# A change to a kernel

A Trainium2 kernel in raw Bass. Each change is traced through the code before it is run; then its result is given, and at the end why.

## The inputs

From the reference program:

~~~python
D_MODEL = 2048
BATCH = 1
SEQ = 256
DEPTH = 1
ATTN_WIDTH = D_MODEL // 2
ATTN_HEAD_DIM = 128
N_ATTN_HEADS = ATTN_WIDTH // ATTN_HEAD_DIM
SSM_WIDTH = D_MODEL - ATTN_WIDTH
SSM_HEAD_DIM = 64
N_SSM_HEADS = SSM_WIDTH // SSM_HEAD_DIM
N_SSM_GROUPS = 2
SSM_HEADS_PER_GROUP = N_SSM_HEADS // N_SSM_GROUPS
D_STATE = 128
SSM_CONV = 4
SSM_CHUNK = 256
SSM_CONV_CH = SSM_WIDTH + 2 * N_SSM_GROUPS * D_STATE
MOBA_BLOCK = 256
MOBA_TOPK = 3
MOBA_Q_CHUNK = 32
REL_BUCKETS = 32
REL_MAX_DIST = 128
FFN_DIM = 5632
FFN_CONV = 3
IN_COLS = 3 * ATTN_WIDTH + 2 * SSM_WIDTH + 2 * N_SSM_GROUPS * D_STATE + N_SSM_HEADS
EPS = 1e-6
GRID_W = 64
MEM_LEN = 256
NA_HEADS = 8
NA_HEAD_DIM = 128
NA_WIDTH = NA_HEADS * NA_HEAD_DIM
NA_ROWS_MAX = 8
NA_COLS = 16
MLA_HEADS = 8
MLA_Q_RANK = 512
MLA_KV_RANK = 256
MLA_NOPE_DIM = 128
MLA_ROPE_DIM = 64
MLA_V_DIM = 128
MLA_QK_DIM = MLA_NOPE_DIM + MLA_ROPE_DIM
MLA_WIDTH = MLA_HEADS * MLA_V_DIM
ROPE_THETA = 10000.0
Q_BLOCK = 128
X_HEADS = 4
def setup_inputs(seed=0):
    out = dict(first_inputs(seed))
    for name, value in second_inputs(seed + 1).items():
        if name != "x":
            out[name + "_2"] = value
    return out
def setup_inputs(seed=0):
    import zlib
    import numpy as np
    out = dict(_drawn_inputs(seed))
    spreads = {}
    factors = {'norm_mix_g': 2.761,
     'conv_ssm_b': 8.0,
     'd_skip': 4.111,
     'ssm_norm_g': 3.47,
     'norm_ffn_g': 3.278,
     'conv_ffn_b': 8.0,
     'ln_mix_2': 2.926,
     'q_norm_2': 8.0,
     'kv_norm_2': 4.916,
     'na_out_norm_2': 5.122,
     'mla_out_norm_2': 5.479,
     'ln_mem_2': 8.0,
     'mem_norm_2': 8.0,
     'ln_ffn_2': 5.037,
     'final_norm_2': 2.789}
    for name, (base, spread) in spreads.items():
        noise = np.random.default_rng([zlib.crc32(name.encode()), seed]).standard_normal(out[name].shape)
        drawn = base * np.exp(spread * noise) if base else spread * noise
        out[name] = __import__('jax').numpy.asarray(drawn.astype(out[name].dtype))
    for name, factor in factors.items():
        out[name] = (out[name] * factor).astype(out[name].dtype)
    return out
~~~

## The kernel

This version passes the check below. Parts that the changes do not touch are left out, as marked.

~~~python
from contextlib import ExitStack
import numpy as np
import concourse.bass as bass
from concourse import mybir
F32 = mybir.dt.float32
F32R = mybir.dt.float32r
I32 = mybir.dt.int32
ALU = mybir.AluOpType
ACT = mybir.ActivationFunctionType
AX_X = mybir.AxisListType.X
P = 128
D = 2048
S = 256
# ... lines 14 to 26 left out
GRID = 64
STREAM = [("xk", 16), ("xv", 16), ("xs", 8), ("dt", 1), ("bz", 12), ("qkv", 24), ("wb", 8), ("wa", 8), ("up", 88), ("down", 44),
# ... lines 29 to 35 left out
H0 = {k: 2 * v for k, v in T0.items()}
GROUPS = [("msum", 1), ("xk", 4), ("xv", 4), ("xs", 2), ("dt", 1), ("bz", 3), ("qkv", 6), ("wb", 4), ("wa", 4), ("up", 22), ("down", 2),
          ("win2", 8), ("uq", 3), ("rot", 1), ("ukv", 4), ("wa2", 4),
          ("wb2", 4), ("xq", 4), ("xo", 4), ("gu", 22), ("down2", 2)]
G0, _g = {}, 0
for _name, _n in GROUPS:
    G0[_name] = _g
# ... lines 43 to 46 left out
ADA_AT, ADA_TURN, ADA_LAST, ADA_SEM = [], [], [], []
_count, _user, _n = [0] * 5, [None] * 5, 0
for _end, _places in ADA_RINGS:
# ... lines 50 to 52 left out
        ADA_AT.append(_places[_i])
        ADA_TURN.append(_count[_i])
        ADA_LAST.append(_user[_i])
        ADA_SEM.append(_i)
        _user[_i] = _n + _k
# ... lines 58 to 67 stand in the diff
    _v += _n
NVEC = _v
CONST = [("tri", 256), ("after", 128), ("ident", 128), ("cos", 256), ("sin", 256), ("rot", 128), ("fold", 32)]
C0, _c = {}, 0
for _name, _n in CONST:
# ... lines 73 to 79 stand in the diff
    AL0[_name], TMP0[_name] = _a, _t
    _a += _n
    _t += _n * _ring
def al_before(name):
    return AL0[name]
def moba_at(u):
    return AL0["moba"] + u if u < 2 else AL0["moba2"] + u - 2
def tmp_before(name):
    return TMP0[name]
K0 = {"mem": 0, "mix": 4, "ffn": 8, "lnmix": 12, "qkv": 20}
NORM = {_n: _i + 1 for _i, _n in enumerate(["mem", "mix", "mixs", "moba", "ffn", "lnmix", "qkv", "na", "mla"])}
# ... lines 91 to 113 left out
def block_program(nc, stream, ada, xT, memT, vecs, consts, onehot, relb, rpb_dram, fin_row, out, rel_small,
                  rel_dram, k_dram, v_dram):
    ctx = ExitStack()
    with ctx:
        def sb(name, shape, dt=F32):
            return ctx.enter_context(nc.sbuf_tensor(name, shape, dt))
        def sem(name):
            return ctx.enter_context(nc.semaphore(name))
# ... lines 122 to 126 left out
        a_hi, a_lo = a_both[:, :, 0, :], a_both[:, :, 1, :]
# ... lines 128 to 135 left out
        vec = sb("vec", [P, NVEC])
# ... lines 137 to 143 left out
        def region(r, chunks=8, at=0):
            a = r * 2048 + at * S
            return arena[:, a:a + chunks * S].rearrange("p (c t) -> p c t", t=S)
# ... lines 147 to 156 left out
        tab_hot, tab_rel = arena[0:32, 6144:6656], arena[0:32, 6656:6664]
# ... lines 158 to 166 left out
        ps = ctx.enter_context(nc.psum_tensor("ps", [P, 8, 512], F32))
        tab_row = stage_v[0:8, 0:REL]
        dt_row = stage_v[0:16, REL:REL + S]
        def xtok(t, lo, n):
            half, at = lo // 512, lo % 512
            return stage_v[:, lo:lo + n] if t == 0 else v_r[:, half, 512 + at:512 + at + n]
        scratch = arena[:, 14336:15360]
        row_a, row_b, row_c = rstd[:, 0:S], rstd[:, S:2 * S], rstd[:, 2 * S:3 * S]
        def part(k):
            return stage_v[:, k * S:(k + 1) * S]
        def part2(k):
# ... lines 178 to 183 stand in the diff
            return small[:, 40 + 4 * i + t:41 + 4 * i + t]
        tok_v, tok_u = small[:, 16:18], small[:, 18:20]
        TOKENS = {"na": small[:, 20:22], "mla": small[:, 22:24], "lnmem": small[:, 24:26], "lnffn": small[:, 40:42]}
        def token(name, t):
            return TOKENS[name][:, t:t + 1]
# ... lines 189 to 192 left out
        def staging(k):
            at = k % 2 * 1024
            s = arena[:, 12288 + at:13312 + at] if k < 4 else work[:, at:at + 1024]
# ... lines 196 to 200 left out
        def tmp_of(k):
            return tmp[:, k % 2, :].rearrange("p (c t) -> p c t", t=S)
        def head_gain(h):
            return col("na_g", h) if h < 8 else col("mla_g", h - 8)
# ... lines 205 to 210 left out
        def operand_at(name, n):
            return 8 if name == "down" and n == 2 else n % 2 * 4
        def ada_part(p):
            return ps[:, 4 + 2 * p:6 + 2 * p, :].rearrange("p b n -> p (b n)")
# ... lines 215 to 220 stand in the diff
        ada_landed = [sem(f"ada_landed{i}") for i in range(5)]
        hi_ready, lo_ready = sem("hi_ready"), sem("lo_ready")
        half_used = sem("half_used")
        evac = [sem("evac0"), sem("evac1")]
        evac_b = sem("evac_b")
        ones_ready = sem("ones_ready")
# ... lines 227 to 229 left out
        tmp_ready, ah_ready, al_ready = sem("tmp_ready"), sem("ah_ready"), sem("al_ready")
        hid_ready, hs_ready, hl_ready = sem("hid_ready"), sem("hs_ready"), sem("hl_ready")
        silu_ready, tap_ready = sem("silu_ready"), sem("tap_ready")
        scr_stored, rel_landed = sem("scr_stored"), sem("rel_landed")
        rel_ps, rel_row = sem("rel_ps"), sem("rel_row")
# ... lines 235 to 241 left out
        c_ready = sem("c_ready")
# ... lines 243 to 264 left out
        def col(name, i=0, n=1):
            return vec[:, V0[name] + i:V0[name] + i + n]
        def const(name, a=0, b=None):
            width = dict(CONST)[name]
            return con[:, C0[name] + a:C0[name] + (width if b is None else b)]
        def acc(G):
            return ps[:, 2 * (G % 2):2 * (G % 2) + 2, :].rearrange("p b (c t) -> p (b c) t", t=S)
# ... lines 272 to 281 left out
        def ada_slot(n):
            at = ADA_AT[n] - 15360
            return arena[:, ADA_AT[n]:ADA_AT[n] + 1024] if at < 0 else work[:, 3072 + at:4096 + at]
        def head_out(u, chunks):
            if chunks == 1:
                return ps[:, 6 + u % 2:7 + u % 2, 0:S]
            return acc(u)[:, 0:chunks, :]
# ... lines 289 to 298 left out
        def _(sp):
            def stream_tile(t, first=False, i=None, step=4):
                if not first:
                    sp.wait_ge(lo_ready, 2 * t - 2 * RAW + 2 if i is None else i * 2 * step + (2 * t - 2 * RAW + 2))
                sp.dma_start(raw[:, t % RAW], stream[t if i is None else i * step + t])\
                  .then_inc(raw_landed[t % RAW], 16)
            def ada_row(n):
                if ADA_LAST[n] is not None:
# ... lines 307 to 311 left out
                if ADA_AT[n] == 15360 and n < ADA_Q + 4:
                    sp.wait_ge(al_ready, al_before("mix") + 4)
                if n == ADA_X:
                    sp.wait_ge(r_ready, NORM["mixs"])
# ... lines 316 to 349 left out
            with sp.Fori(0, 8) as g:
                for s in range(8):
                    stream_tile(101 + s, i=g, step=8)
# ... lines 353 to 384 left out
        def _(pool):
            pool.memset(ones[:, :], 1.0).then_inc(ones_ready, 1)
            def low_part(h, i=None):
                pool.wait_ge(hi_ready, h + 1 if i is None else i * 8 + (h + 1))
                pool.tensor_tensor(w_lo[:, h % SLOTS], raw_half(h), w_hi[:, h % SLOTS].bitcast(F32),
                                   ALU.subtract).then_inc(lo_ready, 1)
# ... lines 391 to 396 left out
        def _(act):
            def hi(h, base):
                n = base if h is None else h + base
                tile_slot = (base // 2) % 4
                count = 16 * (base // 8 + 1)
                if h is None and base == 0:
                    act.wait_ge(first_landed, 16)
                else:
                    act.wait_ge(raw_landed[tile_slot], count if h is None else h * 2 + count)
                if h is not None or base >= SLOTS:
# ... lines 407 to 414 left out
            def gained(dst, src, gain, n=4):
                for j in range(n):
                    ins = act.activation(dst[:, j, :], src[:, j, :], ACT.Copy, scale=gain(j))
                return ins
# ... lines 419 to 424 left out
            def operand(name, q, at, free):
                k = tmp_before(name) + q
                act.wait_ge(tmp_ready, k + 1)
                act.wait_ge(half_used, free)
                act.copy(a_hi[:, at:at + 4, :], tmp_of(k)).then_inc(ah_ready, 1)
            def load_bias(u, kind, h):
                slot = bias[:, u % 2, :]
                if kind == "moba":
# ... lines 433 to 437 left out
            def exp_head(u):
                act.wait_ge(max_ready, u + 1)
                src = logit[:, u % 2, :] if u < 16 else ps[:, 4 + u % 2, :]
                for qt in range(2):
                    ins = act.activation(prob[:, u % 2, keys(u, qt)], src[:, keys(u, qt)],
                                         ACT.Exp, bias=small[:, 4 * (u % 2) + qt:4 * (u % 2) + qt + 1],
                                         scale=1.0 if u < 16 else 192 ** -0.5,
                                         accum_out=small[:, 8 + 4 * (u % 2) + qt:9 + 4 * (u % 2) + qt])
                ins.then_inc(exp_done, 1)
                if u < 6:
                    load_bias(u + 2, "moba", u + 2)
                elif 8 <= u < 14:
# ... lines 450 to 452 left out
                n = 512 if u >= 8 else 384
                act.copy(probT[:, u % 2, 0:n], ps[:, 6 + u % 2, 0:n]).then_inc(pt_copied, 1)
            def head_operand(u, queries, at, gain, free):
                act.wait_ge(o_ready, u + 1)
                o = ps[:, 6 + u % 2, 0:S]
# ... lines 458 to 476 stand in the diff
            act.dma_start(con[:, :], consts).then_inc(s_const, 16)
            def spill_out(g):
                G = G0["xk"] + g
                act.wait_ge(evac[G % 2], G // 2 + 1)
                act.dma_start(k_dram[g] if g < 4 else v_dram[g - 4], stage(g)).then_inc(spill[g], 16)
            def mix_operand(q):
                k = tmp_before("mix") + q
                act.wait_ge(xr_ready, q + 1)
                t = tmp_of(k)
                for j in range(4):
                    c = 4 * q + j
                    ins = act.activation(t[:, j, :], t[:, j, :], ACT.Identity, bias=mod[:, 1, c:c + 1],
                                         scale=mod[:, 0, c:c + 1])
                ins.then_inc(tmp_ready, 1)
                operand("mix", q, 4 * q, 58 + 2 * q)
            for h in range(2, 64):
                hi(None, h + 3)
                if h == 3:
                    square2(2, memory[:, 8:12, :])
                if h == 4:
                    square2(3, memory[:, 12:16, :])
# ... lines 498 to 500 left out
                if h in (29, 31, 33, 35):
                    q = (29, 31, 33, 35).index(h)
                    act.wait_ge(s_res[q], 16)
                    square2(K0["mix"] + q, res_quad(q))
                if h in (44, 50, 57):
# ... lines 506 to 511 left out
                    for t in range(2):
                        ins = act.activation(st[:, t, :], acc_tok(G)[:, t, :], ACT.Copy, scale=tok(0, t))
# ... lines 514 to 525 left out
            for t in range(2):
                ins = act.activation(st[:, t, :], acc_tok(G)[:, t, :], ACT.Copy, scale=tok(0, t))
# ... lines 528 to 539 left out
            def first_taps(name, g, j, par):
                act.wait_ge(half_used, H0[name] + 8 * g + 8)
                for c in range(4):
                    act.activation(conv[:, par, c, :], acc(G0[name] + g)[:, c, :], ACT.Identity,
                                   scale=col("cs_w", 4 * (4 * j + c) + 3), bias=col("cs_b", 4 * j + c))\
# ... lines 545 to 567 left out
            act.activation(dts[:, 3, 0:16], col("alog", 0, 16), ACT.Exp).then_inc(dt_exp, 1)
            his(hb + 16, 3)
            for j in range(2):
# ... lines 571 to 574 left out
                act.activation(z_r[:, 4 * j:4 * j + 4, :], acc(G), ACT.Silu).then_inc(evac[G % 2], 1)
# ... lines 576 to 579 left out
            def qkv_out(g):
# ... lines 581 to 587 left out
                if g < 4:
                    act.copy(region(0, 16)[:, 4 * g:4 * g + 4, :], acc(G)).then_inc(evac[G % 2], 1)
# ... lines 590 to 592 left out
            def mixs_high(q):
                act.wait_ge(y_scaled, q + 1)
                act.wait_ge(half_used, hq + 46 + 2 * q)
                act.copy(a_hi[:, 8 + 4 * q:12 + 4 * q, :], z_r[:, 4 * q:4 * q + 4, :]).then_inc(ah_ready, 1)
# ... lines 597 to 611 left out
            def segment_in(h):
# ... lines 613 to 615 left out
                for r, row in ((seg_hi, 4), (seg_lo, 5)):
                    act.activation(r[:, h % 2, 0:S], tri, ACT.Copy, scale=dts[:, row, h:h + 1])
# ... lines 618 to 682 left out
            act.activation(row_b, ps[:, 4, 0:S], ACT.Ln, scale=1.0 / D, bias=small[:, 36:37]).then_inc(log_ready, 1)
            act.wait_ge(log_ready, 1)
            act.activation(row_a, row_b, ACT.Exp, scale=-0.5).then_inc(root_ready, 1)
# ... lines 686 to 692 left out
            def ffn_silu(g, i=None):
                act.wait_ge(taps_ready, g + 1 if i is None else i * 2 + (g + 1))
                act.activation(conv[:, g % 2, 0:2, :], conv[:, g % 2, 0:2, :], ACT.Silu).then_inc(silu_ready, 1)
            def hidden_high(name, n):
# ... lines 697 to 701 left out
                act.copy(a_hi[:, a:a + 4, :], hidden[:, 4 * quad:4 * quad + 4, :]).then_inc(hs_ready, 1)
# ... lines 703 to 728 left out
            def with_gain(name, q, gain):
                if q >= 2:
                    act.wait_ge(al_ready, al_before(name) + q - 1)
                k = tmp_before(name) + q
                gained(tmp_of(k), res[:, 4 * q:4 * q + 4, :], gain).then_inc(tmp_ready, 1)
# ... lines 734 to 737 left out
            def fin_squares(q):
                square2(K0["lnmix"] + 2 * q, res_quad(q))
                act.wait_ge(sq2_ready, K0["lnmix"] + 2 * q + 1)
                gained(res_quad(q), res_quad(q), lambda j: col("fin_g", 4 * q + j)).then_inc(fg_ready, 1)
# ... lines 742 to 765 left out
            gained(ckv_r[:, 0:4, :], ckv_r[:, 0:4, :], lambda j: col("q_g", j)).then_inc(tmp_ready, 1)
# ... lines 767 to 788 left out
            gained(ckv_r[:, 4:6, :], ckv_r[:, 4:6, :], lambda j: col("kv_g", j), 2).then_inc(tmp_ready, 1)
# ... lines 790 to 812 left out
            def side(i):
                if i == 2:
                    act.wait_ge(tmp_ready, t_qkv + 1)
                    act.wait_ge(half_used, hw2 + 58)
                    act.copy(a_hi[:, 8:12, :], ckv_r[:, 0:4, :]).then_inc(ah_ready, 1)
                if i == 3:
                    act.wait_ge(tmp_ready, t_qkv + 2)
                    act.wait_ge(half_used, hw2 + 59)
                    act.copy(a_hi[:, 12:14, :], ckv_r[:, 4:6, :]).then_inc(ah_ready, 1)
                if i in (14, 15):
# ... lines 823 to 827 left out
                    for t in range(2):
                        ins = act.activation(v2_r[:, t, 512 * j:512 * j + 512], acc_tok(G)[:, t, :], ACT.Copy,
                                             scale=tok(1, t))
# ... lines 831 to 850 left out
            act.wait_ge(al_ready, al_before("mla") + 8)
# ... lines 852 to 864 left out
            def turned_high(name, q, free):
                act.wait_ge(quad_turned, (4 if name == "lnffn" else 0) + q + 1)
                act.wait_ge(half_used, free)
                gained(a_hi[:, 4 * q:4 * q + 4, :], quad_turned_at(q), lambda j: col(name + "_g", 4 * q + j)).then_inc(ah_ready, 1)
# ... lines 869 to 888 left out
            def exp_x(u):
                act.wait_ge(max_ready, u + 1)
                for qt in range(2):
                    ins = act.activation(prob[:, u % 2, qt * S:(qt + 1) * S], ps[:, 4, qt * S:(qt + 1) * S],
                                         ACT.Exp, bias=small[:, 4 * (u % 2) + qt:4 * (u % 2) + qt + 1],
                                         scale=512 ** -0.5,
# ... lines 895 to 903 left out
            def xo_high(q, src):
                act.wait_ge(half_used, hx + 26 + 2 * q)
                act.copy(a_hi[:, 4 * q:4 * q + 4, :], src).then_inc(ah_ready, 1)
# ... lines 907 to 948 left out
            def gate_silu(g, i=None):
                halves = hg + 8 * g + 8
                act.wait_ge(half_used, halves if i is None else i * 16 + halves)
                for t in range(2):
                    ins = act.activation(conv[:, g % 2, t, :], acc_tok(G0["gu"] + g)[:, t, 0:S], ACT.Silu,
                                         scale=tok(0, t))
# ... lines 955 to 961 left out
            def gate_two(g, i=None):
                h = None if i is None else i * 16
# ... lines 964 to 977 left out
            def fin2_square(q, t):
                at = 2048 + q % 2 * 1024 + 512 * t
                act.activation(work[:, at:at + 512], res_tok(q)[:, t, :], ACT.Square,
# ... lines 981 to 986 left out
            def fin2_scaled(t):
                act.wait_ge(fin_ready, t + 1)
                for q in range(2):
                    y = res_tok(q)[:, t, :]
                    act.activation(y, y, ACT.Copy, scale=fin_y[:, t:t + 1]).then_inc(out_scaled if q == 0 else out_own, 1)
# ... lines 992 to 1002 left out
                fin2_scaled(t)
        @block.tensor
        def _(pe):
            def wait_half(h, i=None, step=0):
# ... lines 1007 to 1017 stand in the diff
                                  stop=False, skip_group_check=True)
                        pe.matmul(o, w_hi[:, h % SLOTS, w], a_lo[:, c0 + k, :], start=False, stop=False,
                                  skip_group_check=True)
                wait_half(h, i, step)
                for k in range(2):
                    for f in range(chunks):
                        mm = pe.matmul(out4[:, f, :], w_lo[:, h % SLOTS, cols(k, f)], a_hi[:, c0 + k, :], start=False,
                                       stop=last and k == 1, skip_group_check=True)
                mm.then_inc(half_used, 1)
            def half_chunks(h, out2, c0, first, last, chunks_ready):
                wait_high(h)
                for k in range(2):
                    w = slice(k * 512, k * 512 + 512)
                    pe.wait_ge(fh_ready, chunks_ready + k)
                    for t in range(2):
                        pe.matmul(out2[:, t, :], a_hi[:, c0 + k, t * P:(t + 1) * P], w_hi[:, h % SLOTS, w],
                                  start=first and k == 0, stop=False, skip_group_check=True)
                    pe.wait_ge(fl_ready, chunks_ready + k)
                    for t in range(2):
                        pe.matmul(out2[:, t, :], a_lo[:, c0 + k, t * P:(t + 1) * P], w_hi[:, h % SLOTS, w],
                                  start=False, stop=False, skip_group_check=True)
                wait_half(h)
                for k in range(2):
                    w = slice(k * 512, k * 512 + 512)
                    for t in range(2):
                        mm = pe.matmul(out2[:, t, :], a_hi[:, c0 + k, t * P:(t + 1) * P], w_lo[:, h % SLOTS, w],
                                       start=False, stop=last and k == 1, skip_group_check=True)
                mm.then_inc(half_used, 1)
            def half_two(h, g, c0, first, last, i=None, step=0):
                def cols(k, f):
                    return slice(k * 512 + f * P, k * 512 + (f + 1) * P)
                wait_high(h, i, step)
                for k in range(2):
                    for f in range(4):
                        pe.matmul(acc_two(g)[:, f], w_hi[:, h % SLOTS, cols(k, f)], a_both[:, c0 + k],
                                  start=first and k == 0, stop=False, skip_group_check=True)
                wait_half(h, i, step)
                for k in range(2):
                    for f in range(4):
                        mm = pe.matmul(acc_two(g)[:, f, 0, :], w_lo[:, h % SLOTS, cols(k, f)],
                                       a_hi[:, c0 + k, :], start=False, stop=last and k == 1, skip_group_check=True)
                mm.then_inc(half_used, 1)
            def half_N(h, out2, c0, first, last, i=None, step=0):
                wait_high(h, i, step)
                for k in range(2):
                    for t in range(2):
                        w, a = slice(k * 512, k * 512 + 512), slice(t * P, (t + 1) * P)
                        pe.matmul(out2[:, t, :], a_hi[:, c0 + k, a], w_hi[:, h % SLOTS, w],
                                  start=first and k == 0, stop=False, skip_group_check=True)
                        pe.matmul(out2[:, t, :], a_lo[:, c0 + k, a], w_hi[:, h % SLOTS, w],
                                  start=False, stop=False, skip_group_check=True)
                wait_half(h, i, step)
                for k in range(2):
                    for t in range(2):
                        w, a = slice(k * 512, k * 512 + 512), slice(t * P, (t + 1) * P)
                        mm = pe.matmul(out2[:, t, :], a_hi[:, c0 + k, a], w_lo[:, h % SLOTS, w],
                                       start=False, stop=last and k == 1, skip_group_check=True)
                mm.then_inc(half_used, 1)
            def group_up(g, i=None):
                G, h0 = G0["up"] + g, H0["up"] + 8 * g
                n = G // 2
                pe.wait_ge(evac[G % 2], n if i is None else i + n)
                for s in range(8):
                    half_N(h0 + s, acc_up(g), 2 * s, s == 0, s == 7, i, 16)
            def al_quad(k):
                pe.wait_ge(al_ready, k)
            def group(kind, G, h0, al=None, i=None, chunks=4):
                n = G // 2
                pe.wait_ge(evac[G % 2], n if i is None else i + n) if (i is not None or n) else None
                for s in range(8):
                    if al is not None and s % 2 == 0:
                        al_quad(al + s // 2 + 1)
                    if kind == "T":
                        half_T(h0 + s, acc(G), 2 * s, s == 0, s == 7, chunks, i, 16)
                    else:
                        half_N(h0 + s, acc_tok(G), 2 * s, s == 0, s == 7, i, 16)
            def groups(kind, name, a, b, al=None):
                G, h = G0[name], H0[name]
                if al is not None:
                    group(kind, G + a, h + 8 * a, al)
# ... lines 1098 to 1106 left out
            def half_of(kind, name, n, per=8, c0=0, al=None):
                g, s = n // per, n % per
                G, h = G0[name] + g, H0[name] + n
                if s == 0:
                    pe.wait_ge(evac[G % 2], G // 2)
                if al is not None and s % 2 == 0:
                    al_quad(al + s // 2 + 1)
                if kind == "T":
                    half_T(h, acc(G), c0 + 2 * s, s == 0, s == per - 1)
                else:
                    half_N(h, acc_tok(G), c0 + 2 * s, s == 0, s == per - 1)
            def ada_sum(s, bank=7, at=0):
# ... lines 1119 to 1122 left out
                for r in range(4):
                    mm = pe.matmul(ps[32 * r:32 * r + 32, bank, at:at + 16], const("fold"), blocks[:, r, :],
# ... lines 1125 to 1136 left out
                    mm = pe.matmul(o[:, t:t + 1], part_[:, t * P:(t + 1) * P], ones[:, 0:1], start=True, stop=True,
                                   skip_group_check=True)
                mm.then_inc(r_summed, 1)
            def transposed(src, o):
                for t in range(2):
# ... lines 1142 to 1154 stand in the diff
                if n == 40:
                    pe.wait_ge(s_const, 16)
                    pe.wait_ge(row_ready, 1)
                    pe.wait_ge(fold_ready, 2)
                    transposed(row_c, ps[:, 7, S:2 * S])
                    ada_sum(0)
                if n == 43:
# ... lines 1162 to 1169 stand in the diff
            G, h = G0["dt"], H0["dt"]
            pe.wait_ge(evac[G % 2], G // 2)
            wait_half(h)
            wait_half(h + 1)
            o = acc_tok(G)[0:16, 0, 0:S]
            for k in range(16):
                w = slice(k * 16, (k + 1) * 16)
                pe.matmul(o, w_hi[:, h % 4, w], a_hi[:, k, :], start=k == 0, stop=False, skip_group_check=True)
                pe.matmul(o, w_hi[:, h % 4, w], a_lo[:, k, :], start=False, stop=False, skip_group_check=True)
                mm = pe.matmul(o, w_lo[:, h % SLOTS, w], a_hi[:, k, :], start=False, stop=k == 15,
# ... lines 1180 to 1187 left out
            for n in range(24):
# ... lines 1189 to 1192 left out
                half_of("T", "bz", n)
            def beside(a, b):
                for h in range(a, b):
                    n = h - H0["qkv"]
                    if n < 48:
                        half_of("T" if n < 32 else "N", "qkv", n)
                    else:
                        half_of("T", "wb", n - 48, 4, 8, al_before("mixs") if n < 52 else None)
# ... lines 1201 to 1232 left out
            def state_pair(c):
# ... lines 1234 to 1239 left out
                for t, (a, b, at) in enumerate([(0, S, 0), (S, S + P, P)]):
                    for h in (2 * c, 2 * c + 1):
                        lo = 64 * (h % 2)
                        mm = pe.matmul(head_state(c)[lo:lo + 64, at:S], xtok(t, h * 64, 64), mix_m[:, h % 4, a:b],
# ... lines 1244 to 1256 left out
            row_sums("mixs", (ps[:, 6, 0:S], [early(0)]), (ps[:, 6, S:2 * S], [early(1)]))
# ... lines 1258 to 1279 left out
            def bank_free(u):
                if u >= 2:
                    pe.wait_ge(al_ready, moba_at(u - 2) + 1 if u < 10 else al_before("na") + u - 9)
            def turn(u):
# ... lines 1284 to 1287 left out
                if u < 8:
                    for kt, qt in ((0, 0), (0, 1), (1, 1)):
                        at = keys(u, qt).start + kt * P
                        mm = pe.transpose(ps[:, 6 + u % 2, (kt + qt) * P:(kt + qt + 1) * P], prob[:, u % 2, at:at + P],
# ... lines 1292 to 1386 left out
            def down(name, hs0):
# ... lines 1388 to 1390 left out
                def step(half, n, i, first, last):
                    par = n % 2
                    base_n = base + 4 * n
                    pe.wait_ge(hl_ready, hs0 + n + 1 if i is None else i * 2 + (hs0 + n + 1))
# ... lines 1395 to 1410 left out
                def last_step(n):
                    pe.wait_ge(hl_ready, hs0 + n + 1)
                    for t in range(2):
                        a = slice(t * P, (t + 1) * P)
                        for s in range(4):
                            h, c0 = base + 4 * n + s, n % 2 * 4 + 2 * (s % 2)
# ... lines 1417 to 1459 left out
            def win2_half(n):
# ... lines 1461 to 1467 left out
                c0 = (2 * s + 8) % 16
# ... lines 1469 to 1602 left out
            def values_x(u):
# ... lines 1604 to 1607 left out
                if x == 3:
                    pe.wait_ge(al_ready, al_before("xo") + 3)
# ... lines 1610 to 1636 left out
        def _(dve):
# ... lines 1638 to 1641 left out
            def settle(extra=None):
                dve.wait_ge(dve_step, linked[0] if extra is None else extra + linked[0])
            def chunked(ap):
                return ap.rearrange("p (c t) -> p c t", t=S)
            def ada_narrow(n):
# ... lines 1647 to 1670 left out
                at = 32 * (hs % 2) + 16 * u
# ... lines 1672 to 1700 left out
            def fold_half(hs, sums):
                s, p = hs // 2, hs % 2
                at = 13312 if hs >= 10 else 12288 if hs == 8 else 11264
# ... lines 1704 to 1719 left out
                dve.tensor_tensor(mod[:, s, :], ps[:, bank, at:at + 16], col("b_ada", 16 * sl, 16), ALU.add)\
# ... lines 1721 to 1753 left out
            def low(name, q, at, src):
                dve.wait_ge(ah_ready, al_before(name) + q + 1)
                dve.tensor_tensor(a_lo[:, at:at + 4, :], src, a_hi[:, at:at + 4, :].bitcast(F32),
                                  ALU.subtract).then_inc(al_ready, 1)
            def low_of_ring(name, q, at):
                low(name, q, at, tmp_of(tmp_before(name) + q))
            def res_quad(q):
                return res[:, 4 * q:4 * q + 4, :]
            def token_scaled(name, q, n):
                if q >= 2:
                    dve.wait_ge(al_ready, al_before(name) + q - 1)
# ... lines 1765 to 1776 left out
            def quad_in(name, q):
                if q >= 2:
                    dve.wait_ge(al_ready, al_before(name) + q - 1)
                turned(res_tok(q), quad_turned_at(q)).then_inc(quad_turned, 1)
            def turned_low(name, q):
                dve.wait_ge(ah_ready, al_before(name) + q + 1)
                for j in range(4):
                    c = 4 * q + j
                    ins = dve.scalar_tensor_tensor(out=a_lo[:, c, :], in0=quad_turned_at(q)[:, j, :], scalar=col(name + "_g", c),
                                                   in1=a_hi[:, c, :].bitcast(F32), op0=ALU.mult, op1=ALU.subtract)
                ins.then_inc(al_ready, 1)
# ... lines 1788 to 1804 left out
            def out_rows(dst, G, row, halves, n=4):
                dve.wait_ge(half_used, halves)
                dve.tensor_tensor(dst, acc(G)[:, 0:n, :], over_chunks(row, n), ALU.mult).then_inc(evac[G % 2], 1)
            def tok_copy(at, n, src, width=2):
                dve.wait_ge(tok_ps, n)
                dve.tensor_copy(small[:, at:at + width],
# ... lines 1811 to 1846 left out
            def head_low(u, at, gain, n):
                dve.wait_ge(ah_ready, n)
                dve.scalar_tensor_tensor(out=a_lo[:, at, :], in0=ps[:, 6 + u % 2, 0:S], scalar=gain,
                                         in1=a_hi[:, at, :].bitcast(F32), op0=ALU.mult, op1=ALU.subtract)\
                   .then_inc(al_ready, 1)
# ... lines 1852 to 1854 left out
            def residual(q, src, halves, signal, gate=None):
                dve.wait_ge(half_used, halves)
                r = res[:, 4 * q:4 * q + 4, :]
                if gate is None:
# ... lines 1859 to 1865 left out
            def hidden_low(hs0, n):
                dve.wait_ge(hs_ready, hs0 + n + 1)
                quad, a = n % 11, operand_at("down" if hs0 == 0 else "down2", n)
                dve.tensor_tensor(a_lo[:, a:a + 4, :], hidden[:, 4 * quad:4 * quad + 4, :],
                                  a_hi[:, a:a + 4, :].bitcast(F32), ALU.subtract).then_inc(hl_ready, 1)
# ... lines 1871 to 1882 left out
            def convolve(dst, src, w, b, taps, signal, extra=None, first=None):
                if first is None:
# ... lines 1885 to 1887 left out
                for shift in range(1, taps):
                    if first is None or shift > 1:
                        settle(extra)
                    for c in range(4):
                        if first is not None and shift == 1:
                            dve.wait_ge(tap_ready, first + c // 2 * 2 + 2)
# ... lines 1894 to 1899 left out
            def conv_ssm(name, g, j, par):
                G = G0[name] + g
                dve.wait_ge(half_used, H0[name] + 8 * g + 8)
                convolve(conv[:, par], acc(G), lambda c, t: col("cs_w", 4 * (4 * j + c) + t),
                         lambda c: col("cs_b", 4 * j + c), 4, evac[G % 2], first=4 * j)
            G = G0["msum"]
# ... lines 1906 to 1916 stand in the diff
            dve.wait_ge(rel_ps, 1)
            settle()
            dve.tensor_copy(tab_row[:, 0:S], ps[0:8, 1, 0:S]).then_inc(rel_row, 1)
            add_up(2, early(2))
            add_up(3, early(3))
# ... lines 1922 to 1924 left out
            means("mem", (v, D))
# ... lines 1926 to 1932 left out
            for h in range(7, 64):
                if h % 8 == 0 and h <= 32:
                    g = h // 8 - 1
                    G = G0["xk"] + g
                    st = stage(g).rearrange("p (c t) -> p c t", t=S)
                    out_rows(st, G, row_c, h)
                if h in (30, 32, 34, 36):
                    q = (h - 30) // 2
                    add_up(K0["mix"] + q, early(q))
# ... lines 1942 to 1945 left out
                if h == 43:
                    means("mix", (ps[:, 6, 0:S], D))
# ... lines 1948 to 1951 left out
                if h in (45, 48):
                    q = (45, 48).index(h)
                    token_scaled("mix", q, q + 1)
                if h == 62:
                    low_of_ring("mix", 0, 0)
                    token_scaled("mix", 2, 3)
            low_of_ring("mix", 1, 4)
            token_scaled("mix", 3, 4)
            low_of_ring("mix", 2, 8)
            low_of_ring("mix", 3, 12)
# ... lines 1962 to 1974 left out
            for t in range(2):
                ins = dve.tensor_tensor(dts[:, 0, 16 * t:16 * t + 16], acc_tok(G)[:, 1, 16 * t:16 * t + 16],
                                        col("dtb", 0, 16), ALU.add)
# ... lines 1978 to 2019 left out
            dve.tensor_tensor(dts[:, 5, :], dts[:, 11, :], dts[:, 4, :], ALU.subtract).then_inc(dts_ready, 1)
# ... lines 2021 to 2038 left out
            def gate_y(c):
                dve.wait_ge(y_ready, 2 * c + 2)
                o = head_state(c)
                link(dve.scalar_tensor_tensor(out=o, in0=xs_r[:, c, :], scalar=col("dskip", c), in1=o,
# ... lines 2043 to 2064 left out
                ins = dve.scalar_tensor_tensor(out=z_r[:, c, :], in0=z_r[:, c, :], scalar=col("ssm_g", c),
                                               in1=ps[:, 7, g * S:(g + 1) * S], op0=ALU.mult, op1=ALU.mult)
# ... lines 2067 to 2093 left out
            dve.wait_ge(al_ready, moba_at(7) + 1)
# ... lines 2095 to 2163 left out
            def turn_up(g, i=None):
                G, halves = G0["up"] + g, H0["up"] + 8 * g + 8
                dve.wait_ge(half_used, halves if i is None else i * 16 + halves)
# ... lines 2167 to 2172 left out
                dve.wait_ge(evac[G % 2], G // 2 + 1 if i is None else i + (G // 2 + 1))
            def up_conv(g, i=None, extra=None):
                turn_up(g, i)
                if g >= 2:
                    dve.wait_ge(hid_ready, g - 1 if i is None else i * 2 + (g - 1))
# ... lines 2178 to 2183 left out
            def up_gate(g, i=None):
                base = 3 + g + 1
                dve.wait_ge(silu_ready, base if i is None else i * 2 + base)
# ... lines 2187 to 2322 left out
            def side(i):
                if i == 2:
                    low("qkv", 0, 8, ckv_r[:, 0:4, :])
                if i == 3:
                    dve.wait_ge(ah_ready, al_before("qkv") + 2)
                    dve.tensor_tensor(a_lo[:, 12:14, :], ckv_r[:, 4:6, :], a_hi[:, 12:14, :].bitcast(F32),
                                      ALU.subtract).then_inc(al_ready, 1)
# ... lines 2330 to 2505 left out
    both = np.stack([gate.reshape(k, -1, 256), value.reshape(k, -1, 256)], axis=2)
# ... lines 2507 to 2512 left out
    after = (p[:, None] > p[None, :]).astype(np.float32)
# ... lines 2514 to 2532 left out
def _near(rpb):
# ... lines 2534 to 2538 left out
    row, at = np.broadcast_arrays(7 + r - 2 * qt - q // GRID, np.clip(15 - c + k, 0, 30))
    return np.where(inside, rpb[:, row, at], np.float32(MASKED)).reshape(NH, P, 512)
def _layout(a):
# ... lines 2542 to 2568 left out
    parts = {"c": _cols(a["c"][0]), "b_ada": _cols(a["b_ada"][0]), "mix_g": _cols(a["norm_mix_g"][0]),
# ... lines 2570 to 2577 left out
             "dtb": np.tile(a["dt_bias"][0], (P, 1)), "alog": np.tile(a["a_log"][0], (P, 1))}
    vecs = np.concatenate([parts[n] for n, _ in VEC], axis=1)
# ... lines 2580 to 2600 left out
~~~

## The check

Each version is built for the chip and then run in the instruction-level simulator with its race detector on. The run must end, and the outputs must be finite and agree with the reference within bounds. A version can fail by a data race, a semaphore race, a deadlock, NaN or inf, wrong values, a read of memory that it has not written, or a refusal by the build. The simulator fills memory that was never written with NaN and refuses most reads of bytes that still belong to an earlier tile.

## Change 1, to the kernel above

~~~diff
--- before.py
+++ after.py
@@ -58,10 +58,10 @@
     _n = _end
 ADA_Z, ADA_Q, ADA_X = 80, 104, 144
 NARROW = 96
-VEC = [("c", 16), ("b_ada", 96), ("mix_g", 16), ("attn_g", 8), ("ssm_g", 8), ("cs_w", 48),
+VEC = [("c", 16), ("mem_g", 16), ("b_ada", 96), ("mix_g", 16), ("attn_g", 8), ("ssm_g", 8), ("cs_w", 48),
        ("cs_b", 12), ("dskip", 8), ("ffn_g", 16), ("cf_b", 88), ("cf_w", 264),
        ("fin_g", 16), ("lnmix_g", 16), ("q_g", 4), ("kv_g", 2), ("na_g", 8), ("mla_g", 8),
-       ("lnmem_g", 16), ("mem_g", 16), ("lnffn_g", 16), ("dtb", 16), ("alog", 16)]
+       ("lnmem_g", 16), ("lnffn_g", 16), ("dtb", 16), ("alog", 16)]
 V0, _v = {}, 0
 for _name, _n in VEC:
     V0[_name] = _v
@@ -73,7 +73,7 @@
     C0[_name] = _c
     _c += _n
 NCONST = _c
-SPLITS = [("mem", 4, 1), ("mix", 4, 1), ("moba", 2, 0), ("mixs", 2, 0), ("moba2", 6, 0), ("lnmix", 4, 1),
+SPLITS = [("mix", 4, 1), ("moba", 2, 0), ("mixs", 2, 0), ("moba2", 6, 0), ("lnmix", 4, 1),
           ("qkv", 2, 1), ("na", 8, 0), ("mla", 8, 0), ("lnmem", 4, 1), ("xo", 4, 0), ("lnffn", 4, 1)]
 AL0, TMP0, _a, _t = {}, {}, 0, 0
 for _name, _n, _ring in SPLITS:
@@ -178,6 +178,9 @@
             return scratch[:, k * S:(k + 1) * S]
         fin_ln = small[:, 48:64]
         fin_sq, fin_v, fin_u, fin_y = small[:, 48:56], small[:, 56:58], small[:, 58:60], small[:, 60:62]
+        def mem_scaled(c):
+            at = 4 + c // 2 % 2 + 2 * (c // 4 % 2 == 0)
+            return ps[:, at, c % 2 * S:c % 2 * S + S]
         def res_tok(q):
             return res[:, 4 * q:4 * q + 4, :].rearrange("p (t c) n -> p t (c n)", t=2)
         def tok(i, t):
@@ -215,6 +218,7 @@
         def stage(g):
             return arena[:, g * 1024:(g + 1) * 1024]
         s_const, s_vec, first_landed = sem("s_const"), sem("s_vec"), sem("first_landed")
+        s_first_vec, mem_high, mem_low = sem("s_first_vec"), sem("mem_high"), sem("mem_low")
         s_res = [sem(f"s_res{q}") for q in range(4)]
         s_mem = [sem(f"s_mem{q}") for q in range(4)]
         raw_landed = [sem(f"raw_landed{i}") for i in range(RAW)]
@@ -458,19 +462,22 @@
                 act.activation(queries, o, ACT.Square).then_inc(hsq_ready, 1)
                 act.wait_ge(half_used, free)
                 act.activation(a_hi[:, at, :], o, ACT.Copy, scale=gain).then_inc(ah_ready, 1)
-            act.dma_start(vec[:, :], vecs).then_inc(s_vec, 16)
+            act.dma_start(vec[:, 0:32], vecs[:, 0:32]).then_inc(s_first_vec, 16)
             act.dma_start(tab_hot, onehot).then_inc(rel_landed, 16)
             act.dma_start(tab_rel, relb).then_inc(rel_landed, 16)
-            act.wait_ge(s_vec, 16)
+            act.wait_ge(s_first_vec, 16)
             act.activation(small[:, 16:32], col("c", 0, 16), ACT.Silu).then_inc(c_ready, 1)
             memory = region(0, 16)
             his(0, 1)
             for q in range(4):
                 act.wait_ge(s_mem[q], 16)
                 if q >= 2:
-                    act.wait_ge(al_ready, q - 1)
-                gained(tmp_of(q), memory[:, 4 * q:4 * q + 4, :], lambda j: col("mem_g", 4 * q + j)).then_inc(tmp_ready, 1)
-                operand("mem", q, 4 * q, 0)
+                    act.wait_ge(mem_low, 4 * q - 4)
+                for c in range(4 * q, 4 * q + 4):
+                    act.activation(mem_scaled(c), memory[:, c, :], ACT.Copy, scale=col("mem_g", c))
+                    act.activation(a_hi[:, c, :], memory[:, c, :], ACT.Copy, scale=col("mem_g", c)).then_inc(mem_high, 1)
+                if q == 0:
+                    act.dma_start(vec[:, 32:NVEC], vecs[:, 32:NVEC]).then_inc(s_vec, 16)
                 his(1 + q, 1)
             square2(0, memory[:, 0:4, :])
             square2(1, memory[:, 4:8, :])
@@ -1007,11 +1014,13 @@
                 pe.wait_ge(lo_ready, h + 1 if i is None else i * step + (h + 1))
             def wait_high(h, i=None, step=0):
                 pe.wait_ge(hi_ready, h + 1 if i is None else i * step + (h + 1))
-            def half_T(h, out4, c0, first, last, chunks=4, i=None, step=0):
+            def half_T(h, out4, c0, first, last, chunks=4, i=None, step=0, chunk_ready=None):
                 def cols(k, f):
                     return slice(k * 512 + f * P, k * 512 + (f + 1) * P)
                 wait_high(h, i, step)
                 for k in range(2):
+                    if chunk_ready is not None:
+                        pe.wait_ge(mem_low, chunk_ready + k)
                     for f in range(chunks):
                         o, w = out4[:, f, :], cols(k, f)
                         pe.matmul(o, w_hi[:, h % SLOTS, w], a_hi[:, c0 + k, :], start=first and k == 0 and f % 2 == 0,
@@ -1142,13 +1151,14 @@
                     mm = pe.transpose(o[:, t * P:(t + 1) * P], src[:, t * P:(t + 1) * P], ident)
                 mm.then_inc(tok_ps, 1)
             ident = const("ident")
-            pe.wait_ge(ones_ready, 1)
-            pe.wait_ge(rel_landed, 32)
-            pe.matmul(ps[0:8, 1, 0:S], tab_rel, tab_hot[:, 0:S],
-                      start=True, stop=True).then_inc(rel_ps, 1)
             early4 = [early(k) for k in range(4)]
             for n in range(64):
-                if n == 7:
+                if n == 2:
+                    pe.wait_ge(rel_landed, 32)
+                    pe.matmul(ps[0:8, 1, 0:S], tab_rel, tab_hot[:, 0:S],
+                              start=True, stop=True).then_inc(rel_ps, 1)
+                if n == 8:
+                    pe.wait_ge(ones_ready, 1)
                     row_sums("mem", (ps[:, 7, 0:S], early4))
                 if n == 8:
                     pe.wait_ge(rel_row, 1)
@@ -1162,8 +1172,10 @@
                     row_sums("mix", (ps[:, 6, 0:S], early4))
                 if n == 62:
                     ada_sum(1)
-                if n < 32:
-                    half_of("T", "xk", n, al=al_before("mem") if n < 8 else None)
+                if n < 8:
+                    half_T(H0["xk"] + n, acc(G0["xk"]), 2 * n, n == 0, n == 7, chunk_ready=2 * n + 1)
+                elif n < 32:
+                    half_of("T", "xk", n)
                 else:
                     half_of("N", "xv", n - 32)
             groups("T", "xs", 0, 2, al=al_before("mix"))
@@ -1906,11 +1918,14 @@
             dve.engine_nop().then_inc(evac[G % 2], 1)
             link(dve.memset(tab_row[:, S:REL], MASKED))
             dve.memset(small[:, 36:37], EPS)
+            dve.wait_ge(c_ready, 1)
+            for c in range(16):
+                dve.wait_ge(mem_high, c + 1)
+                dve.tensor_tensor(a_lo[:, c, :], mem_scaled(c), a_hi[:, c, :].bitcast(F32), ALU.subtract)\
+                   .then_inc(mem_low, 1)
+            dve.wait_ge(mem_low, 16)
             dve.wait_ge(s_vec, 16)
             dve.tensor_tensor(fin_ln, col("fin_g", 0, 16), col("lnmix_g", 0, 16), ALU.mult)
-            dve.wait_ge(c_ready, 1)
-            for q in range(4):
-                low_of_ring("mem", q, 4 * q)
             add_up(0, early(0))
             add_up(1, early(1))
             ada_rows(2)
~~~

### Trace

1. The hunks, in order.
 - `VEC`: "mem_g" moves to columns 16..31 of `vec`; "b_ada" and those after it, up to "lnmem_g", shift by 16.
 - `SPLITS`: "mem" goes, so every `AL0` falls by 4 and every `TMP0` by 4.
 - `mem_scaled(c)`: a new view of PSUM banks 4 to 7.
 - New semaphores `s_first_vec`, `mem_high`, `mem_low`.
 - ScalarE: the vector load is split in two; the memory loop writes PSUM and `a_hi` chunk by chunk.
 - `half_T`: gains `chunk_ready`, a wait on `mem_low`.
 - TensorE: the relative-bias matmul moves to n == 2, the "mem" row sums to n == 8, and halves 0..7 use `half_T` directly.
 - VectorE: 16 subtractions into `a_lo` replace `low_of_ring("mem", ...)`, and the `s_vec` wait comes after them.

2. `VEC` and the split load. "c" takes 0..15 and "mem_g" 16..31, so `vec[:, 0:32]` covers both, and `act.wait_ge(s_first_vec, 16)` precedes the Silu and every `col("mem_g", c)`. The host builds `vecs` with `parts[n] for n, _ in VEC`, so the host columns move alike. The rest is loaded after q == 0 with `.then_inc(s_vec, 16)`, and VectorE waits `s_vec` before `fin_ln`. Does ScalarE read the rest too early? It no longer waits on `s_vec` itself. Its printed later reads, such as `cs_w` in `first_taps`, follow the mix operand, which waits `xr_ready` and uses `mod`; `mod` is written by VectorE from `b_ada`, after VectorE's `s_vec` wait. The lines raising `xr_ready` are left out, but nothing printed shows an early read.

3. `SPLITS`. "mix" now starts at 0 in both tables. Printed waits go through `al_before`, `moba_at` and `tmp_before`. The memory phase no longer touches `tmp`, `ah_ready`, `al_ready` or `tmp_ready`, so removing four from each count matches. `tmp_of(k)` keeps its parity because the shift is 4. `al_before("mem")` has no printed user left; `K0["mem"]` is a separate table. This closes.

4. Where `mem_scaled` lands, with `at = 4 + c // 2 % 2 + 2 * (c // 4 % 2 == 0)`:
 - c = 0, 1: bank 6, columns 0:256 and 256:512.
 - c = 2, 3: bank 7.
 - c = 4, 5: bank 4; c = 6, 7: bank 5.
 - c = 8, 9: bank 6; 10, 11: bank 7; 12, 13: bank 4; 14, 15: bank 5.
 Two chunks share each bank. All writes are fp32 on 128 partitions, legal for ScalarE, and each VectorE subtraction has one PSUM input, which is also legal.

5. Is a bank refilled before it is read? ScalarE at q = 2 waits `mem_low` >= 4 before rewriting banks 6 and 7, and VectorE's reads of c = 0..3 carry increments 1..4. At q = 3 it waits 8, covering c = 4..7. The bytes of a reused view are therefore ordered.

6. Does the wait graph close on itself? VectorE waits `c_ready`, raised by the Silu before the memory loop, then `mem_high` >= c + 1. ScalarE between quads runs `his(1 + q, 1)`, which may need `half_used` once slots are reused. Half 0 on TensorE needs `hi_ready`, `lo_ready` and `mem_low` >= 1 and 2, fed by chunks 0 and 1 from q = 0. Half 1 needs 3 and 4, also q = 0. At n == 2 TensorE waits `rel_landed` >= 32, two DMAs issued earlier; half 2 needs 5 and 6, from q = 1. ScalarE reaches q = 1 after one converted half, so there is no cycle. The last, half 7, waits `mem_low` 15 and 16, which q = 3 supplies.

7. TensorE's moved work. The bias matmul writes bank 1; the first xk group is G = 1, `acc(1)` = banks 2 and 3. VectorE waits `rel_ps` after its memory loop and two `add_up` calls, and TensorE waits `rel_row` at n == 8, before G = 2 writes banks 0 and 1. The "mem" row sums write bank 7 at n == 8, after half 7 has waited `mem_low` 16, so VectorE has finished with bank 7. This closes. The dropped `evac[1]` wait for G = 1 had threshold `G // 2` = 0, so nothing is lost.

8. The ordering inside one bank, first trip. ScalarE runs:
 `act.activation(mem_scaled(c), memory[:, c, :], ...)` into bank 6 columns 0:256, then `act.activation(a_hi[:, c, :], ...).then_inc(mem_high, 1)`, then c = 1: `mem_scaled(1)` into bank 6 columns 256:512.
 VectorE runs `dve.wait_ge(mem_high, c + 1)` with c = 0, so it starts at `mem_high` = 1, and reads `mem_scaled(0)`, bank 6 columns 0:256.
 Is `mem_scaled(1)` held until that read ends? ScalarE's only wait on `mem_low` is `if q >= 2`, at the head of a quad. Between c = 0 and c = 1 there is no wait at all. Is VectorE held until `mem_scaled(1)` is done? That would take `mem_high` >= 2, and it asks for 1. So a ScalarE write and a VectorE read of bank 6, on all four quadrants, have no order in either direction.

9. Do disjoint columns make this harmless? By the Trainium skill's page on PSUM, two engines on one bank and quadrant at the same time collide even on disjoint columns, ScalarE against VectorE included; the hardware does not arbitrate. The safe unit is the bank, not the address. The printed convolution respects that: it waits `tap_ready` at `first + c // 2 * 2 + 2`, both chunks of a bank, before VectorE's shift 1. The new loop has no such rounding.

10. Middle and last trips. c = 4: VectorE starts at `mem_high` = 5 and reads bank 4 while ScalarE's next instruction writes chunk 5 in bank 4. c = 14: it starts at 15 and reads bank 5, with `mem_scaled(15)` writing bank 5. Odd chunks are safe: at c = 1 the next ScalarE PSUM write is bank 7, and at c = 3 it is bank 4. So the exposure is at every even chunk, eight times.

11. Would timing hide it? On the first chunk VectorE has only cheap work and `c_ready` ahead of it, so it is probably already waiting when `mem_high` reaches 1. That increment falls just as ScalarE goes on to `mem_scaled(1)`, so the overlap is close to certain, and an ordering-based detector needs no overlap.

12. Weighing. The chunk order, counts, column layout and wait graph hold on the printed lines. The fault is step 8: from c = 0, VectorE's read of bank 6 is unordered with ScalarE's write of chunk 1 in that bank. Values would otherwise agree, since the bytes are disjoint. The forecast is a data race in the form of a PSUM bank conflict, met at the first memory chunks.

Verdict before the run: it fails with a data race (chance of passing: 12 in 100).

### Result

The version failed with a data race.

~~~text
PsumBankConflict: PSUM bank conflict (core 0): DVE READ(ps) and the earlier Activation WRITE(ps) both use PSUM bank 6, partitions 0-31, and nothing orders them: the earlier instruction is Activation instruction #8 and engine DVE is only synchronized with Activation instructions through #7.
Prior Instruction I-1042 : ACT Activation out=[dt.float32@ps_set+3328:[[4096, 128], [1, 256]]] in=[dt.float32@arena_set+256:[[15360, 128], [1, 256]], 0, dt.float32@vec_set+17:[[714, 128], [1, 1]], 0] func=ActivationFunctionType.Copy 
Current Instruction I-14289 : DVE TensorTensor wait:S[mem_high]>=1 out=[dt.float32r@a_both_set+256:[[8192, 128], [1, 256]]] in=[dt.float32@ps_set+3072:[[4096, 128], [1, 256]], dt.float32@a_both_set:[[8192, 128], [1, 256]]] op=AluOpType.subtract  update:S[mem_low]++1
~~~

## Trying a fix

Step 8 found this: `DVE TensorTensor wait:S[mem_high]>=1` is the subtraction for c = 0, reading at `ps_set+3072`; `I-1042`, Activation #8, writes chunk 1 at `ps_set+3328`, also bank 6. VectorE must wait for both chunks, as the `tap_ready` rounding does; one line covers all eight pairs.

~~~diff
--- before.py
+++ after.py
@@ -1921,5 +1921,5 @@
             dve.wait_ge(c_ready, 1)
             for c in range(16):
-                dve.wait_ge(mem_high, c + 1)
+                dve.wait_ge(mem_high, c // 2 * 2 + 2)
                 dve.tensor_tensor(a_lo[:, c, :], mem_scaled(c), a_hi[:, c, :].bitcast(F32), ALU.subtract)\
                    .then_inc(mem_low, 1)
~~~

VectorE now waits for `mem_high` 2, 4, up to 16, so both writes of a bank precede both reads. The refills at q = 2 and q = 3 still wait for `mem_low` 4 and 8. Both chunks of a pair come from one quad with no wait between them, so no cycle arises and no count changes. The remaining risk is a second fault in left-out lines, such as another early user of banks 4 to 7 or an unordered read of `vec`. Chance of passing: 85 in 100.

The patched version passed the check.

The pass bears out that rounding the wait up to the bank's second chunk ends the conflict, and that neither a cycle nor a second fault was hidden behind it; it was not run on a chip. This is a cure. It gives up letting VectorE subtract an even chunk while ScalarE writes the odd one; the split load and the per-chunk increments stay.

## Why change 1 failed

The rule is that of step 9: the unit that two engines must keep apart in PSUM is the bank and quadrant, not the address.

The earlier kernel put the scaled values in the `tmp` ring in SBUF, so these lines had no bank to share, and it signalled once per quad of four chunks. Change 1 moved the values to PSUM and also went to one signal per chunk, which is half a bank. A signal per quad would have covered two whole banks; the signal after an even chunk leaves ScalarE's write to the other half of the same bank uncovered.

On a chip (not run), an overlap raises `PSUM_COLLISION`, and the skill says colliding readers mostly get wrong data, so harm is likely.

The trace in hindsight. The forecast was right, by the right cause. Step 8 decided it, and step 10's count of eight exposures recounts correctly: c = 0, 2, up to 14.

Step 6 is wrong in a detail: "ScalarE reaches q = 1 after one converted half". `his(0, 1)` and then `his(1 + q, 1)` with q = 0 both precede q = 1, so it is two; the absence of a cycle still stands.

Step 2 partly rests on the left-out lines that raise `xr_ready`, and step 11's closeness in time is a guess. The first result settles step 8 but not the later waits; the patched version, which keeps the refill waits, the split load and the column layout, passed with them.

To carry over. When a hand-over between ScalarE and VectorE moves into PSUM, check the order by bank and quadrant: list the producer's PSUM accesses after each increment, up to its next wait on the consumer that covers the read in question, and see whether one falls in a bank and quadrant that the consumer is then reading. Such an access must come before the increment that the consumer waits for, or itself wait for the consumer.
